# A change to a kernel

A Trainium2 kernel in Tile for eight cores. Each change is traced through the code before it is run; then its result is given, and at the end why.

## The inputs

From the reference program:

~~~python
D_MODEL = 1024
BATCH = 1
SEQ = 512
DEPTH = 2
N_A_LAYERS = DEPTH // 2
N_B_LAYERS = DEPTH - N_A_LAYERS
CONV_KERNEL = 31
HEAD_DIM = 64
N_HEADS = D_MODEL // HEAD_DIM
DILATED_GROUPS = ((128, 1), (512, 4), (2048, 16))
N_DGROUPS = len(DILATED_GROUPS)
GROUP_WIDTH = N_HEADS * HEAD_DIM
BLOCK = 128
ROPE_THETA = 10000.0
N_EXPERT_GROUPS = 4
EXPERTS_PER_GROUP = 4
N_EXPERTS = N_EXPERT_GROUPS * EXPERTS_PER_GROUP
TOP_K_INNER = 2
D_EXPERT = D_MODEL // 2
EPS = 1e-6
kernel_name = "yoco_conformer_dilated_attn_hmoe"
_drawn_inputs = setup_float32
def setup_float32(seed: int = 0) -> dict:
    key = jax.random.key(0)
    ks = jax.random.split(key, 24)
    f32 = jnp.float32
    D = D_MODEL
    def nrm(k, shape, fan_in):
        return jax.random.normal(k, shape, f32) * (fan_in ** -0.5)
    def gain(k, shape):
        return 1.0 + 0.05 * jax.random.normal(k, shape, f32)
    def bias(k, shape):
        return 0.02 * jax.random.normal(k, shape, f32)
    return {
        "x": jax.random.normal(ks[0], (BATCH, SEQ, D), f32),
        "a_norm": gain(ks[1], (N_A_LAYERS, D)),
        "a_w_in": nrm(ks[2], (N_A_LAYERS, D, 2 * D), D),
        "a_b_in": bias(ks[3], (N_A_LAYERS, 2 * D)),
        "a_w_dw": nrm(ks[4], (N_A_LAYERS, CONV_KERNEL, D), CONV_KERNEL),
        "a_b_dw": bias(ks[5], (N_A_LAYERS, D)),
        "a_ln_g": gain(ks[6], (N_A_LAYERS, D)),
        "a_ln_b": bias(ks[7], (N_A_LAYERS, D)),
        "a_w_out": nrm(ks[8], (N_A_LAYERS, D, D), D),
        "a_b_out": bias(ks[9], (N_A_LAYERS, D)),
        "kv_norm": gain(ks[10], (D,)),
        "w_kv": nrm(ks[11], (D, 2 * N_DGROUPS * GROUP_WIDTH), D),
        "b_norm": gain(ks[12], (N_B_LAYERS, D)),
        "b_w_q": nrm(ks[13], (N_B_LAYERS, D, N_DGROUPS * GROUP_WIDTH), D),
        "b_w_o": nrm(ks[14], (N_B_LAYERS, GROUP_WIDTH, D), GROUP_WIDTH),
        "ffn_norm": gain(ks[15], (DEPTH, D)),
        "router_group": nrm(ks[16], (DEPTH, D, N_EXPERT_GROUPS), D),
        "router_expert": nrm(ks[17], (DEPTH, N_EXPERT_GROUPS, D, EXPERTS_PER_GROUP), D),
        "w_gate": nrm(ks[18], (DEPTH, N_EXPERTS, D, D_EXPERT), D),
        "w_up": nrm(ks[19], (DEPTH, N_EXPERTS, D, D_EXPERT), D),
        "w_down": nrm(ks[20], (DEPTH, N_EXPERTS, D_EXPERT, D), D_EXPERT),
        "final_norm": gain(ks[21], (D,)),
    }
def setup_float32(seed=0):
    import zlib
    import numpy as np
    out = dict(_drawn_inputs(seed))
    spreads = {}
    factors = {'kv_norm': 3.571, 'b_norm': 8.0}
    for name, (base, spread) in spreads.items():
        noise = np.random.default_rng([zlib.crc32(name.encode()), seed]).standard_normal(out[name].shape)
        drawn = base * np.exp(spread * noise) if base else spread * noise
        out[name] = __import__('jax').numpy.asarray(drawn.astype(out[name].dtype))
    for name, factor in factors.items():
        out[name] = (out[name] * factor).astype(out[name].dtype)
    return out
def setup_inputs():
    return {k: jnp.asarray(v).astype(jnp.bfloat16) for k, v in setup_float32(0).items()}
~~~

## The kernel

This version passes the check below. Parts that the changes do not touch are left out, as marked.

~~~python
import ml_dtypes
import numpy as np
import concourse.bass as bass
from concourse import mybir
from contextlib import ExitStack
F16 = mybir.dt.float16
BF = mybir.dt.bfloat16
F32 = mybir.dt.float32
F32R = mybir.dt.float32r
I32 = mybir.dt.int32
ALU = mybir.AluOpType
AF = mybir.ActivationFunctionType
# ... lines 13 to 16 left out
def input_shard_spec():
    c8 = ("core_a", "core_b", "hbm")
    return {
        "a_w_dw": (None, None, c8),
        "a_b_dw": (None, c8),
# ... lines 22 to 25 left out
CW = {}
def _consts():
# ... lines 28 to 44 left out
        ("l2", (i[:, None] < 64) & (t[:, None] < t[None, :])),
        ("ones2", np.repeat(i[:, None] < 64, 128, axis=1)),
        ("sel", sel.reshape(128, 512)),
        ("blk", np.repeat(i[:, None] // 32 == np.arange(4)[None, :], 2, axis=1)),
        ("none", none), ("diag", diag), ("prev", prev), ("diag2", diag), ("m4", m4),
        ("diagT", diag.T), ("prevT", prev.T), ("m4T", m4.T),
    ]
    off = 0
    for n, a in parts:
        CW[n] = (off, a.shape[1])
        off += a.shape[1]
    big = np.concatenate([np.asarray(a, np.float32) for _, a in parts], 1).astype(ml_dtypes.bfloat16)
    pos = np.arange(512, dtype=np.float32)
    inv = (np.float32(10000.0) ** (-np.arange(0, 64, 2, dtype=np.float32) / np.float32(64))).astype(np.float32)
    ang = (pos[:, None] * inv[None, :]).astype(np.float32)
    cos, sin = np.cos(ang).T, np.sin(ang).T
    cs = np.concatenate([np.concatenate([cos] * 4, 0), np.concatenate([sin, -sin, sin, -sin], 0)], 1)
    return np.eye(128, dtype=np.float32).astype(ml_dtypes.bfloat16), big, cs.astype(np.float32)
def kernel(tc, ins, outs):
# ... lines 64 to 69 stand in the diff
    P = es.enter_context(tc.sbuf_pool(name="pers", bufs=1))
    PS = es.enter_context(tc.psum_pool(name="ps", bufs=7))
    PW = es.enter_context(tc.psum_pool(name="pw", bufs=1))
    pa = tc.sbuf_pool(name="pa", bufs=1, side="right")
    PA = pa
    pa = PA.__enter__()
    def ps(dt=F32, n=512):
        return PS.tile([128, n], dt, tag="ps", name="ps")
    def dump(name, ap, shape, dt=F32):
        if DBG is None:
            return
        d = DBG(name, shape, dt)
        SP.dma_start(out=d[:], in_=ap)
    def after(inst, dep):
        tc.add_manual_dep(inst.ins, dep.ins.name, mybir.DependencyInfo(mybir.DependencyClass.Sync, mybir.DependencyReason.DATA))
        return inst
    def rsqrt_bits(y, t, v):
        V.tensor_scalar(t.bitcast(I32), v.bitcast(I32), 1, None, op0=ALU.logical_shift_right)
        V.tensor_scalar(y.bitcast(I32), t.bitcast(I32), -1.0, float(0x5F3759DF), op0=ALU.mult, op1=ALU.add)
    def newton_col(pool, y, v, tag):
        n = y.shape[1]
        t = pool.tile([128, n], F32, tag=tag + "t", name="nt")
        hv = pool.tile([128, n], F32, tag=tag + "h", name="nh")
        rsqrt_bits(y, t[:], v)
        V.tensor_scalar(hv[:], v, -0.5, None, op0=ALU.mult)
        for _ in range(2):
            if n == 1:
                V.scalar_tensor_tensor(t[:], y, hv[:], y, ALU.mult, ALU.mult)
            else:
                V.tensor_tensor(t[:], y, y, ALU.mult)
                V.tensor_tensor(t[:], t[:], hv[:], ALU.mult)
# ... lines 101 to 121 stand in the diff
    SP.dma_start(out=sn[24:32, :], in_=ins["b_norm"][0].rearrange("(k p) -> k p", p=128))
    wout = P.tile([128, 8, 1024], BF, tag="wo", name="wout")
    wsr = ins["a_w_out"][0].rearrange("(k p) n -> p k n", p=128)
    xo = pa.tile([128, 512], BF, name="xo")
    for h in range(2):
        SP.dma_start(out=xo[64 * h:64 * h + 64, :], in_=ins["x"][0, bass.ds(pid * 64, 64), 512 * h:512 * h + 512])
    def bcast_row(src, name, pool=P):
        t = pool.tile([128, 512], BF, name=name)
        for h in range(2):
            SP.dma_start(out=t[64 * h:64 * h + 64, :], in_=src[:, 512 * h:512 * h + 512].broadcast_to([64, 512]))
        return t
    bo = bcast_row(ins["a_b_out"], "bo", pa)
    rg = P.tile([128, 4, 4, 4], BF, name="rg")
    re = P.tile([128, 2, 4, 2, 4, 4], BF, name="re")
    gj = P.tile([128, 4, 4], BF, name="gj")
    SP.dma_start(out=rg[:].rearrange("p a j g -> p a (j g)"), in_=ins["router_group"].rearrange("l (h p j) g -> p (l h) (j g)", p=128, j=4))
    SP.dma_start(out=gj[:], in_=ins["ffn_norm"].rearrange("l (h p j) -> p (l h) j", p=128, j=4))
    for l in range(2):
        SP.dma_start(out=re[:, l].rearrange("p g h j e -> p (g h) (j e)"), in_=ins["router_expert"][l].rearrange("g (h p j) e -> p (g h) (j e)", p=128, j=4))
    for q in range(4):
        SP.dma_start(out=wout[:, 2 * q:2 * q + 2, :], in_=wsr[:, 2 * q:2 * q + 2, :])
    SP.dma_start(out=cb[:], in_=nc.inline_tensor(cbig, name="k_big")[:])
    gff = [bcast_row(ins["ffn_norm"][l:l + 1, :], f"gff{l}") for l in range(2)]
    gfin = bcast_row(ins["final_norm"].rearrange("(o d) -> o d", o=1), "gfin")
    def alloc_moe(pool, l):
        return (pool.tile([128, 2, 8, 512], BF, name=f"wg{l}"), pool.tile([128, 2, 8, 512], BF, name=f"wu{l}"),
                pool.tile([128, 2, 4, 1024], BF, name=f"wd{l}"))
    def load_moe(w, l, which):
        res = []
        for j in range(2):
            for s in which:
                src = ins[("w_gate", "w_up", "w_down")[s]][l, j].rearrange("(k p) f -> p k f", p=128)
                nk = src.shape[1] // 2
                for q in range(2):
# ... lines 156 to 162 stand in the diff
    V.tensor_copy(onesr[:], onesf[:])
    ones16 = P.tile([128, 128], F16, name="ones16")
    V.memset(ones16[:], 1.0)
    wz = P.tile([128, 512], BF, name="wz")
    V.memset(wz[:], 1.0)
    identf = P.tile([128, 128], F32, name="identf")
    ident16 = P.tile([128, 128], F16, name="ident16")
    V.tensor_copy(identf[:], identb[:])
    G.tensor_copy(ident16[:], identb[:])
    iota = P.tile([128, 192, 16], F16, name="iota")
    def cc_(name):
        o, n = CW[name]
        return cb[:, o:o + n]
    wbank = PW.tile([128, 512], F32, name="wbank")
    def warm(n, dep=None):
        w = wbank
        for _ in range(n):
# ... lines 180 to 212 stand in the diff
    newton_col(pa, rstd4[:], vv[:], "n4")
# ... lines 214 to 219 stand in the diff
    csb = pa.tile([128, 8, 64], F32, name="csb")
    pgq = []
    for hf in range(2):
        cs = slice(256 * hf, 256 * hf + 256)
        pg, pq = ps(), ps()
        for k in range(8):
            T.matmul(pg[:, 0:256], lhsT=wr[:, k, 128:256], rhs=xT[:, k, cs], start=k == 0, stop=k == 7)
# ... lines 227 to 236 stand in the diff
        tg = pa.tile([128, 256], F32, tag="tg", name="tg", bufs=2)
        V.tensor_tensor(tg[:], pg[:, 0:256], rbc[:, cs], ALU.mult)
        th = pa.tile([128, 256], F32, tag="tha", name="tha", bufs=2)
# ... lines 240 to 256 stand in the diff
    V.tensor_scalar(gq[:], snT[:, 24:32], 0.125, None, op0=ALU.mult)
    pairf = P.tile([128, 128], F32, name="pairf")
    G.tensor_copy(pairf[:], cc_("pair"))
    rts = P.tile([128, 2, 2, 4, 20], F32, name="rts")
    for l in range(2):
        gb = gj[:, 2 * l:2 * l + 2, :].unsqueeze(3).broadcast_to([128, 2, 4, 4])
        G.tensor_tensor(rts[:, l, :, :, 0:4], rg[:, 2 * l:2 * l + 2], gb, ALU.mult)
        for g in range(4):
            G.tensor_tensor(rts[:, l, :, :, 4 + 4 * g:8 + 4 * g], re[:, l, g], gb, ALU.mult)
    xb = P.tile([128, 512], F32, name="xb")
    G.tensor_tensor(xb[:], xo[:], bo[:], ALU.add)
    def exchange(pairs, **kw):
        with tc.collective(replica_groups=RG, shared_outs=[d for d, _ in pairs], sems=len(pairs)) as cc:
            for (d, s), sem in zip(pairs, cc.sems):
                cc.remote_dma_broadcast_einops(d, s, remote_sem=sem, **kw)
            for (d, s), sem in zip(pairs, cc.sems):
                cc.wait_inc(sem, 16, acquire=[d])
    A2A = dict(rearrange="R p S f -> S p R f")
    AG = dict(repeat="R p f -> S p R f")
    x1 = P.tile([128, 512], F32, tag="xA", name="x1")
    with tc.sbuf_pool(name="ln", bufs=1) as L:
        cin = L.tile([128, 8, 64], F32, name="cin")
        exchange([(cin[:], csb[:])], **A2A)
        dump("cin", cin[:].rearrange("p a b -> p (a b)"), [128, 512])
        c2 = L.tile([128, 8, 128], F32R, name="c2")
        gate0 = A.activation(c2[:, :, 64:128], cin[:], AF.Square)
        V.tensor_copy(c2[:, :, 0:64], cin[:])
        pm = ps()
# ... lines 285 to 290 stand in the diff
        var = L.tile([128, 64], F32, name="var")
        warm(4, i_mu)
        V.scalar_tensor_tensor(var[:], pm[:, 64:128], 1.0 / 1024, mu2[:], ALU.mult, ALU.subtract)
        i_var = V.tensor_scalar(var[:], var[:], 0.0, 1e-6, op0=ALU.max, op1=ALU.add)
        rs = L.tile([128, 64], F32, name="rs")
        newton_col(L, rs[:], var[:], "n64")
        warm(2, i_var)
        d = L.tile([128, 8, 64], F32, name="d")
        th = L.tile([128, 8, 64], F32, name="thl")
        s = L.tile([128, 8, 64], F32, name="s")
# ... lines 301 to 314 stand in the diff
            V.tensor_tensor(slo[:, qs], s[:, qs], shi[:, qs], ALU.subtract)
            for pi, sx in enumerate((shi, slo)):
                for r in range(4 * q, 4 * q + 4):
                    for h in range(2):
                        T.matmul(px[64 * h:64 * h + 64, :], lhsT=sx[:, r, :], rhs=wout[:, r, 512 * h:512 * h + 512],
                                 start=(pi == 0 and r == 0), stop=(pi == 1 and r == 7))
# ... lines 321 to 337 stand in the diff
        A.activation(jk[:], x[:], AF.Square, accum_out=sq[:])
        pp = ps()
        T.matmul(pp[:, 0:1], lhsT=pairf[:], rhs=sq[:], start=True, stop=True)
        v = pool.tile([128, 1], F32, tag="rv", name="rv")
        V.tensor_scalar(v[:], pp[:, 0:1], 1e-6, None, op0=ALU.add)
        r = pool.tile([128, 1], F32, tag="rr", name="rr")
        newton_col(pool, r[:], v[:], "n1")
        return r
    def moe(x, xout, l, w):
        wg, wu, wd = w
        with tc.sbuf_pool(name=f"moe{l}", bufs=1, reuse_waits="tile") as M:
            jk = M.tile([128, 512], F32, tag="th", name="rjk", bufs=2)
            sq = M.tile([128, 1], F32, name="rsq")
            A.activation(jk[:], x[:], AF.Square, accum_out=sq[:])
            hT2 = M.tile([128, 4, 2, 128], F32, tag="S", name="hT2")
            hv = x[:].rearrange("p (c j) -> p j c", j=4)
            for jj in range(2):
                pt = ps()
                for j in range(2):
                    T.transpose(pt[:, 128 * j:128 * j + 128], hv[:, 2 * jj + j, :], identf[:])
                src = pt[:, 0:256].rearrange("p (j h t) -> p j h t", j=2, h=2)
                for u in range(2):
                    (V.tensor_copy if jj == 0 else A.copy)(hT2[:, 2 * jj:2 * jj + 2, :, 64 * u:64 * u + 64], src)
            pr = ps()
            T.matmul(pr[:, 0:1], lhsT=pairf[:], rhs=sq[:], start=True, stop=True)
            rv = M.tile([128, 1], F32, name="rv")
            V.tensor_scalar(rv[:], pr[:, 0:1], 1e-6, None, op0=ALU.add)
            r = M.tile([128, 1], F32, name="rr")
            newton_col(M, r[:], rv[:], "n1")
            h16 = M.tile([128, 512], F16, name="h16")
            hall = M.tile([128, 8, 512], F16, tag="hall", name="hall")
            V.scalar_tensor_tensor(h16[:], x[:], r[:], gff[l][:], ALU.mult, ALU.mult)
            pl = ps()
# ... lines 371 to 378 left out
            warm(8, i_lg)
            gm = M.tile([128, 1], F32, name="gm")
            V.tensor_reduce(gm[:], lg[:, 0:4], axis=AX.X, op=ALU.max)
# ... lines 382 to 384 left out
            V.tensor_tensor(sel[:], lg[:, 4:20].rearrange("p (g e) -> p g e", g=4), pen[:].unsqueeze(2).broadcast_to([128, 4, 4]), ALU.add)
# ... lines 386 to 389 left out
            V.tensor_scalar(nm1[:], m8[:, 0:1], -1.0, None, op0=ALU.mult)
            ngm = M.tile([128, 1], F32, name="ngm")
            V.tensor_scalar(ngm[:], gm[:], -1.0, None, op0=ALU.mult)
            ee = M.tile([128, 16], F32, name="ee")
            A.activation(ee[:], self2, AF.Exp, bias=nm1[:])
            eg = M.tile([128, 4], F32, name="eg")
            sg = M.tile([128, 1], F32, name="sg")
            A.activation(eg[:], lg[:, 0:4], AF.Exp, bias=ngm[:], accum_out=sg[:])
            gt = M.tile([128, 16], F32, name="gt")
            sw = M.tile([128, 1], F32, name="sw")
            V.scalar_tensor_tensor(gt[:], self2, m8[:, 1:2], ee[:], ALU.is_ge, ALU.mult, accum_out=sw[:])
            den = M.tile([128, 1], F32, name="den")
            V.scalar_tensor_tensor(den[:], sw[:], 2.0, sg[:], ALU.mult, ALU.mult)
            V.reciprocal(den[:], den[:])
            gl = M.tile([128, 16], F32, name="gl")
            i_gl = V.tensor_scalar(gl[:], gt[:], den[:], None, op0=ALU.mult)
            warm(4, i_gl)
            gall = M.tile([128, 8, 16], F32, name="gall")
            exchange([(gall[:], gl[:])], **AG)
            dump(f"gall{l}", gall[:].rearrange("p a b -> p (a b)"), [128, 128])
            gs = M.tile([128, 16], F16, name="gs")
            event = V.tensor_copy(gs[:].rearrange("p (r j) -> p r j", j=2), gall[:, :, bass.ds(pid * 2, 2)])
            mk = M.tile([128, 18], BF, name="mk")
            V.memset(mk[:, 16:18], 0.0)
            V.tensor_scalar(mk[:, 0:16], gs[:], 0.0, None, op0=ALU.is_gt)
            pp = ps()
# ... lines 416 to 423 stand in the diff
            yp = M.tile([128, 2, 8, 256], F16, name="yp")
            S = M.tile([128, 192, 16], F16, tag="S", name="S")
            def onehot(c0, c1, qq):
                n = c1 - c0
                V.tensor_tensor(S[:, c0:c1, :], iota[:, c0:c1, :], qq[:].unsqueeze(1).broadcast_to([128, n, 16]), ALU.is_equal)
            def body(C, add):
                nb = 1 if C == 128 else 2
                fb = 4 // nb
                hg = M.tile([128, 8, 2, C], F16, tag="hg", name="hg")
                for j4 in range(4):
                    pgs = [ps(), ps()]
                    for rr in range(8):
                        for h in range(2):
                            T.matmul(pgs[h][:, 0:2 * C], lhsT=hall[64 * h:64 * h + 64, rr, 128 * j4:128 * j4 + 128],
                                     rhs=S[64 * h:64 * h + 64, 0:C, 2 * rr:2 * rr + 2].rearrange("p c j -> p j c"), start=rr == 0, stop=rr == 7)
# ... lines 439 to 449 stand in the diff
                    for b in range(nb):
                        pg, pu = ps(), ps()
                        for wt, pd in ((wg, pg), (wu, pu)):
                            for f in range(fb):
# ... lines 454 to 510 stand in the diff
                                             rhs=yy[:, 512 * h + 256 * hc:512 * h + 256 * hc + 256],
                                             start=u == 0 and i_ == 0, stop=u == 1 and i_ == len(terms) - 1)
                        dst = yp[:, hc, rr:rr + 2, :].rearrange("p a b -> p (a b)")
                        if add:
                            V.tensor_tensor(dst, py[:], dst, ALU.add)
                        elif rr % 4 == 0:
# ... lines 517 to 535 stand in the diff
            for hc in range(2):
                for rr in range(8):
                    T.matmul(py[:, 256 * hc:256 * hc + 256], lhsT=ident16[:], rhs=yin[:, hc, rr, :], start=hc == 0 and rr == 0, stop=hc == 1 and rr == 7)
            V.tensor_tensor(xout[:], py[:], x[:], ALU.add)
        dump(f"xm{l}", xout[:], [128, 512])
# ... lines 541 to 546 stand in the diff
        V.tensor_scalar(wq[:, k, 3:9, :], wq[:, k, 3:9, :].bitcast(BF), snT[:, 16 + k:17 + k], None, op0=ALU.mult)
    x3 = P.tile([128, 512], F32, tag="xA", name="x3")
    wo = P.tile([128, 8, 1024], BF, tag="wo", name="wo")
    with tc.sbuf_pool(name="att", bufs=1, reuse_waits="tile") as M:
        def msk(name, n, rep):
            o, _ = CW[name]
            return cb[:, o:o + n].unsqueeze(1).broadcast_to([128, rep, n])
        r = rms_scale(M, x2)
        xn = M.tile([128, 512], F16, name="xn")
        V.tensor_scalar(xn[:], x2[:], r[:], None, op0=ALU.mult)
        pt = ps(F16, 512)
        for j in range(4):
            T.transpose(pt[:, 128 * j:128 * j + 128], xn[:, 128 * j:128 * j + 128], ident16[:])
        xnT = M.tile([128, 512], F16, name="xnT")
        V.tensor_copy(xnT[:], pt[:])
        xall = M.tile([128, 8, 512], F16, name="xall")
        exchange([(xall[:], xnT[:])], **AG)
        xa = xall[:].rearrange("p r (j h t) -> p r j h t", j=4, h=2)
        xph = M.tile([128, 8, 4, 128], F16, tag="big8", name="xph")
        xp = xall[:].rearrange("p r (j h i f) -> p j h f r i", j=4, h=2, f=4)
        for k in range(8):
            for p in range(4):
                e = (A.copy if p == 0 and k < 4 else G.tensor_copy)
                ev2 = e(xph[:, k, p, :].rearrange("p (r i) -> p r i", r=8), xp[:, k % 4, k // 4, p])
        wos = ins["b_w_o"][0].rearrange("(k p) n -> p k n", p=128)
        for q in range(4):
            after(SP.dma_start(out=wo[:, 2 * q:2 * q + 2, :], in_=wos[:, 2 * q:2 * q + 2, :]), ev2)
        for i_ in load_moe(mw1, 1, (0, 1, 2)):
            after(i_, ev2)
        qk = M.tile([128, 6, 512], F16, name="qk")
        ab = {}
        def rot(g):
            a, b = ab[g]
            pr = ps()
            T.matmul(pr[:], lhsT=cc_("perm"), rhs=b[:], start=True, stop=True)
            V.tensor_tensor(qk[:, g, :], pr[:], a[:], ALU.add)
        order = [0, 3, 1, 4, 2, 5]
        for n, g in enumerate(order):
            pq = ps()
            for k in range(8):
                T.matmul(pq[:], lhsT=wq[:, k, g, :], rhs=xa[:, :, k % 4, k // 4, :], start=k == 0, stop=k == 7)
            a = M.tile([128, 512], F16, tag="ra", name="ra", bufs=2)
            b = M.tile([128, 512], F16, tag="rb", name="rb", bufs=2)
            V.tensor_tensor(b[:], pq[:], ccst[:, 512:1024], ALU.mult)
            V.tensor_tensor(a[:], pq[:], ccst[:, 0:512], ALU.mult)
# ... lines 592 to 602 left out
        def max0(bp):
            bank = [ps(), ps()]
            for h in range(2):
                if bp == 0:
                    T.matmul(bank[h][:], lhsT=identb[:], rhs=cb[:, CW["none"][0]:CW["none"][0] + 512], start=True, stop=False)
                else:
                    T.matmul(bank[h][:], lhsT=identb[:], rhs=msk("prev", 256, 2), start=True, stop=False)
# ... lines 610 to 616 left out
            for h in range(2):
                V.tensor_reduce(mx0[:, 2 * bp:2 * bp + 2, h], bank[h][:].rearrange("p (u c) -> p u c", u=2), axis=AX.X, op=ALU.max)
        def max12(bp):
            bank = [ps(), ps()]
            for h in range(2):
                T.matmul(bank[h][:], lhsT=identb[:], rhs=msk("diag2", 256, 2), start=True, stop=False)
# ... lines 623 to 628 left out
            for h in range(2):
                V.tensor_reduce(mx12[:, h, 2 * bp:2 * bp + 2], bank[h][:].rearrange("p (u c) -> p u c", u=2), axis=AX.X, op=ALU.max)
        def val0(b):
            pv = ps()
            for k in range(8):
                for u in range(2):
                    T.matmul(pv[64 * u:64 * u + 64, 0:128], lhsT=xa[:, 2 * b + u, k % 4, k // 4, :], rhs=wq[:, k, 6, :], start=k == 0, stop=k == 7)
            A.copy(v0[:, b, :], pv[:, 0:128])
        def val12(p):
            pv = ps()
            for k in range(8):
                T.matmul(pv[:, 0:256], lhsT=xph[:, k, p, :], rhs=wq[:, k, 7:9, :].rearrange("p a b -> p (a b)"), start=k == 0, stop=k == 7)
            A.copy(v12[:, p, :], pv[:, 0:256])
# ... lines 642 to 655 left out
        o_, _ = CW["blk"]
        V.tensor_tensor(mxx[:].rearrange("q b h p -> q b (h p)"), mx12[:].rearrange("q h p -> q (h p)").unsqueeze(1).broadcast_to([128, 4, 8]),
                        cb[:, o_:o_ + 8].rearrange("q (b o) -> q b o", o=2)[:, :, 0:1].broadcast_to([128, 4, 8]), ALU.mult)
        pm = ps()
# ... lines 660 to 667 left out
        for h in range(2):
            V.tensor_tensor(D[:, h, 0:512].rearrange("p (b c) -> p b c", b=4), ident16[:].unsqueeze(1).broadcast_to([128, 4, 128]),
                            nm16[:, h, :].unsqueeze(2).broadcast_to([128, 4, 128]), ALU.mult)
        PT = M.tile([128, 2, 4, 512], F16, tag="big8", name="PT")
        for bi in range(4):
            bank = [ps(), ps()]
            for h in range(2):
                if bi < 2:
# ... lines 676 to 678 left out
                    T.matmul(bank[h][:], lhsT=identb[:], rhs=msk("diagT", 256, 2), start=False, stop=False)
                else:
                    T.matmul(bank[h][:], lhsT=ones16[:], rhs=D[:, h, 0:512].rearrange("p (i f) -> p f i", f=4), start=True, stop=False)
                    T.matmul(bank[h][:], lhsT=identb[:], rhs=msk(("diagT", "m4T")[bi - 2], 128, 4), start=False, stop=False)
            if bi < 2:
# ... lines 684 to 688 left out
                for h in range(2):
                    A.activation(PT[:, h, bi, :], bank[h][:], AF.Exp)
            else:
# ... lines 692 to 694 left out
                for h in range(2):
                    A.activation(PT[:, h, bi, :].rearrange("p (i f) -> p f i", f=4), bank[h][:].rearrange("p (f i) -> p f i", f=4), AF.Exp)
        pd = ps()
        n = 0
        for h in range(2):
            for b in range(4):
                terms = [PT[:, h, b // 2, 256 * (b % 2):256 * (b % 2) + 128], PT[:, h, 2, 128 * b:128 * b + 128], PT[:, h, 3, 128 * b:128 * b + 128]]
                if b:
                    k = b - 1
                    terms.append(PT[:, h, k // 2, 256 * (k % 2) + 128:256 * (k % 2) + 256])
                for i_, t_ in enumerate(terms):
                    T.matmul(pd[:, 4 * h + b:4 * h + b + 1], lhsT=t_, rhs=ones16[:, 0:1], start=i_ == 0, stop=i_ == len(terms) - 1)
                    n += 1
        po = ps()
# ... lines 709 to 724 left out
        V.tensor_tensor(D2[:], ident16[:].unsqueeze(1).broadcast_to([128, 8, 128]), rec16[:].unsqueeze(2).broadcast_to([128, 8, 128]), ALU.mult)
        pr = ps()
# ... lines 727 to 729 left out
        A.copy(rbs[:], pr[:])
# ... lines 731 to 735 left out
        px = ps()
        for rr in range(8):
            for h in range(2):
                T.matmul(px[64 * h:64 * h + 64, :], lhsT=call[:, rr, :], rhs=wo[:, rr, 512 * h:512 * h + 512], start=rr == 0, stop=rr == 7)
        V.tensor_tensor(x3[:], px[:], x2[:], ALU.add)
    dump("x3", x3[:], [128, 512])
    x4f = P.tile([128, 512], F32, tag="xB", name="x4f")
    moe(x3, x4f, 1, mw1)
    with tc.sbuf_pool(name="fin", bufs=1) as M:
        r = rms_scale(M, x4f)
        ob = M.tile([128, 512], BF, name="ob")
        V.scalar_tensor_tensor(ob[:], x4f[:], r[:], gfin[:], ALU.mult, ALU.mult)
        oall = M.tile([128, 8, 512], BF, name="oall")
        exchange([(oall[:], ob[:])], **AG)
        for h in range(2):
            (SP, A)[h].dma_start(out=out[0].rearrange("(r t) (h c) -> h t r c", r=8, h=2)[h], in_=oall[64 * h:64 * h + 64])
    es.close()
~~~

## The check

Each version is built for the chip and then run in the instruction-level simulator with its race detector on. The run must end, and the outputs must be finite and agree with the reference within bounds. A version can fail by a data race, a semaphore race, a deadlock, NaN or inf, wrong values, a read of memory that it has not written, or a refusal by the build. The simulator fills memory that was never written with NaN and refuses most reads of bytes that still belong to an earlier tile. Tile gives a tile its slot at its first write; tiles of one tag take their slots in the order in which the code first writes them, while other ready work may be reordered; a deadlock over slots is found when the kernel is built. The race detector takes semaphore waits and drains, with what follows from them, as order. Queue order serves between TensorE's matmuls and transposes, except in the row-tile case below; on another engine it does not order a compute instruction's write after an earlier compute instruction's read, whatever the distance. It also counts as data races, when nothing orders them, two engines on one PSUM bank and 32-partition quadrant, reads included; two matmuls from different row tiles of one tiling mode into one bank and quadrant; and two Pool instructions in which different Q7 cores both read or both write the same 16 partitions, the cores being counted from each operand's start partition. A wait on an engine's compute instruction covers its earlier compute instructions. Most reads of SBUF or PSUM bytes last written under another tensor's name are refused, padding included.

## Change 1, to the kernel above

~~~diff
--- before.py
+++ after.py
@@ -64,6 +64,7 @@
     nc = tc.nc
     V, A, G, T, SP = nc.vector, nc.scalar, nc.gpsimd, nc.tensor, nc.sync
     ET = mybir.EngineType
+    ENG = [ET.PE, ET.DVE, ET.Activation, ET.Pool, ET.SP]
     out = outs[0]
     eye, cbig, ccs = _consts()
     es = ExitStack()
@@ -101,21 +102,23 @@
             V.scalar_tensor_tensor(y, t[:], 1.5, y, ALU.add, ALU.mult)
     x4 = [pa.tile([128, 1024], BF, name=f"x4_{i}") for i in range(4)]
     win = pa.tile([128, 8, 256], BF, name="win")
-    sm = pa.tile([42, 128], BF, name="sm")
-    sn = pa.tile([32, 128], BF, name="sn")
+    sm = pa.tile([40, 128], BF, name="sm")
+    sn = pa.tile([34, 128], BF, name="sn")
     identb = P.tile([128, 128], BF, name="identb")
     cb = P.tile([128, cbig.shape[1]], BF, name="cb")
-    A.dma_start(out=identb[:], in_=nc.inline_tensor(eye, name="k_eye")[:])
-    for i in range(4):
-        SP.dma_start(out=x4[i][:], in_=ins["x"][0, 128 * i:128 * i + 128, :])
-    A.dma_start(out=sm[0:31, :], in_=ins["a_w_dw"][0])
-    A.dma_start(out=sm[34:42, :], in_=ins["a_norm"][0].rearrange("(k p) -> k p", p=128))
-    A.dma_start(out=sm[31:32, :], in_=ins["a_b_dw"][:, :])
     pid = nc.partition_id(engines=[ET.SP, ET.DVE])
     wsrc = ins["a_w_in"][0].rearrange("(k p) (s c) -> p k s c", p=128, s=2)
-    SP.dma_start(out=sm[32:34, :], in_=ins["a_b_in"][0].rearrange("(s c) -> s c", s=2)[:, bass.ds(pid * 128, 128)])
+    A.dma_start(out=x4[0][:], in_=ins["x"][0, 0:128, :])
+    SP.dma_start(out=x4[1][:], in_=ins["x"][0, 128:256, :])
+    A.dma_start(out=identb[:], in_=nc.inline_tensor(eye, name="k_eye")[:])
+    A.dma_start(out=sm[0:31, :], in_=ins["a_w_dw"][0])
+    A.dma_start(out=sm[32:40, :], in_=ins["a_norm"][0].rearrange("(k p) -> k p", p=128))
+    A.dma_start(out=sm[31:32, :], in_=ins["a_b_dw"][:, :])
     SP.dma_start(out=win[:, :, 128:256], in_=wsrc[:, :, 1, bass.ds(pid * 128, 128)])
     SP.dma_start(out=win[:, :, 0:128], in_=wsrc[:, :, 0, bass.ds(pid * 128, 128)])
+    SP.dma_start(out=x4[2][:], in_=ins["x"][0, 256:384, :])
+    SP.dma_start(out=x4[3][:], in_=ins["x"][0, 384:512, :])
+    SP.dma_start(out=sn[32:34, :], in_=ins["a_b_in"][0].rearrange("(s c) -> s c", s=2)[:, bass.ds(pid * 128, 128)])
     SP.dma_start(out=sn[0:8, :], in_=ins["a_ln_g"][0].rearrange("(k p) -> k p", p=128))
     SP.dma_start(out=sn[8:16, :], in_=ins["a_ln_b"][0].rearrange("(k p) -> k p", p=128))
     SP.dma_start(out=sn[16:24, :], in_=ins["kv_norm"].rearrange("(k p) -> k p", p=128))
@@ -156,7 +159,6 @@
                     res.append(SP.dma_start(out=w[s][:, j, nk * q:nk * q + nk], in_=src[:, nk * q:nk * q + nk]))
         return res
     mw0 = alloc_moe(P, 0)
-    load_moe(mw0, 0, (0, 1))
     onesf = P.tile([128, 128], F32, name="onesf")
     V.memset(onesf[:], 1.0)
     onesr = P.tile([128, 128], F32R, name="onesr")
@@ -180,33 +182,34 @@
             m = T.matmul(w[:], lhsT=wz[:, 0:128], rhs=wz[:], start=True, stop=True)
             if dep is not None:
                 after(m, dep)
-    warm(14)
-    pst = ps(BF, 128)
-    T.transpose(pst[:, 0:42], sm[:], identb[0:42, 0:42])
-    smT = P.tile([128, 42], F32, name="smT")
-    V.tensor_copy(smT[:], pst[:, 0:42])
-    dg = pa.tile([128, 31, 128], F32R, name="dg")
-    for k in range(31):
-        (V if k % 2 == 0 else G).tensor_scalar(dg[:, k, :], identf[:], smT[:, k:k + 1], 0.5, op0=ALU.mult, op1=ALU.mult)
-    hbg = P.tile([128, 1], F32, name="hbg")
-    V.tensor_scalar(hbg[:], smT[:, 33:34], 0.5, None, op0=ALU.mult)
+    warm(7)
     xT = pa.tile([128, 8, 512], F32R, name="xT")
     ssq = pa.tile([128, 4], F32, name="ssq")
     junk = pa.tile([128, 1024], BF, name="junk")
-    for i in range(4):
+    smT = P.tile([128, 40], F32, name="smT")
+    wr = pa.tile([128, 8, 256], F32R, name="wr")
+    def xtr(i):
         pt = ps(BF, 1024)
         for k in range(8):
             T.transpose(pt[:, 128 * k:128 * k + 128], x4[i][:, 128 * k:128 * k + 128], identb[:])
-        dst, src = xT[:, :, 128 * i:128 * i + 128], pt[:].rearrange("p (k c) -> p k c", k=8)
-        if i % 2 == 0:
-            V.tensor_copy(dst, src)
-        else:
-            A.copy(dst, src)
-    for i in range(4):
+        (V.tensor_copy if i % 2 == 0 else A.copy)(xT[:, :, 128 * i:128 * i + 128], pt[:].rearrange("p (k c) -> p k c", k=8))
+    xtr(0)
+    xtr(1)
+    pst = ps(BF, 128)
+    T.transpose(pst[:, 0:40], sm[:], identb[0:40, 0:40])
+    i_sm = V.tensor_copy(smT[:], pst[:, 0:40])
+    warm(3, i_sm)
+    for k in range(8):
+        V.tensor_scalar(wr[:, k, :], win[:, k, :], smT[:, 32 + k:33 + k], None, op0=ALU.mult)
+    xtr(2)
+    xtr(3)
+    for i in (0, 1, 3):
         A.activation(junk[:], x4[i][:], AF.Square, accum_out=ssq[:, i:i + 1])
-    wr = pa.tile([128, 8, 256], F32R, name="wr")
-    for k in range(8):
-        V.tensor_scalar(wr[:, k, :], win[:, k, :], smT[:, 34 + k:35 + k], None, op0=ALU.mult)
+    jk2 = pa.tile([128, 1024], BF, name="jk2")
+    V.scalar_tensor_tensor(jk2[:], x4[2][:], 1.0, x4[2][:], ALU.mult, ALU.mult, accum_out=ssq[:, 2:3])
+    dg = pa.tile([128, 31, 128], F32R, name="dg")
+    for k in range(31):
+        i_dg = G.tensor_scalar(dg[:, k, :], identf[:], smT[:, k:k + 1], 0.5, op0=ALU.mult, op1=ALU.mult)
     vv = pa.tile([128, 4], F32, name="vv")
     V.tensor_scalar(vv[:], ssq[:], 1.0 / 1024, 1e-6, op0=ALU.mult, op1=ALU.add)
     rstd4 = pa.tile([128, 4], F32, name="rstd4")
@@ -214,6 +217,12 @@
     dgr = pa.tile([128, 512], F32, name="dgr")
     for i in range(4):
         V.tensor_scalar(dgr[:, 128 * i:128 * i + 128], identf[:], rstd4[:, i:i + 1], None, op0=ALU.mult)
+    pst = ps(BF, 128)
+    T.transpose(pst[:, 0:34], sn[:], identb[0:34, 0:34])
+    snT = P.tile([128, 34], F32, name="snT")
+    V.tensor_copy(snT[:], pst[:, 0:34])
+    hbg = P.tile([128, 1], F32, name="hbg")
+    V.tensor_scalar(hbg[:], snT[:, 33:34], 0.5, None, op0=ALU.mult)
     rbc = pa.tile([128, 512], F32, name="rbc")
     up = pa.tile([128, 544], F32R, name="up")
     V.memset(up[:, 0:30].bitcast(F32), 0.0)
@@ -227,10 +236,9 @@
         for k in range(8):
             T.matmul(pq[:, 0:256], lhsT=wr[:, k, 0:128], rhs=xT[:, k, cs], start=k == 0, stop=k == 7)
         pgq.append((pg, pq))
-        if hf == 0:
-            psr = ps()
-            T.matmul(psr[:], lhsT=onesf[:], rhs=dgr[:], start=True, stop=True)
-            A.copy(rbc[:], psr[:])
+        psr = ps()
+        T.matmul(psr[:, 0:256], lhsT=onesf[:], rhs=dgr[:, cs], start=True, stop=True)
+        A.copy(rbc[:, cs], psr[:, 0:256])
     for hf in range(2):
         cs = slice(256 * hf, 256 * hf + 256)
         pg, pq = pgq[hf]
@@ -240,17 +248,13 @@
         A.activation(th[:], tg[:], AF.Tanh, bias=hbg[:], scale=0.5)
         ta = pa.tile([128, 256], F32, tag="ta", name="ta", bufs=2)
         V.tensor_tensor(ta[:], pq[:, 0:256], rbc[:, cs], ALU.mult)
-        V.tensor_scalar(ta[:], ta[:], smT[:, 32:33], None, op0=ALU.add)
+        V.tensor_scalar(ta[:], ta[:], snT[:, 32:33], None, op0=ALU.add)
         V.scalar_tensor_tensor(up[:, 30 + 256 * hf:286 + 256 * hf], th[:], 1.0, ta[:], ALU.add, ALU.mult)
         psc = ps()
         for k in range(31):
             T.matmul(psc[:, 0:256], lhsT=dg[:, k, :], rhs=up[:, 256 * hf + k:256 * hf + k + 256], start=k == 0, stop=k == 30)
         A.activation(csb[:].rearrange("p a b -> p (a b)")[:, cs], psc[:, 0:256], AF.Identity, bias=smT[:, 31:32])
-    G.iota(iota[:], [[1, 192], [0, 16]], base=1, channel_multiplier=0, allow_small_or_imprecise_dtypes=True)
-    pst = ps(BF, 128)
-    T.transpose(pst[:, 0:32], sn[:], identb[0:32, 0:32])
-    snT = P.tile([128, 32], F32, name="snT")
-    V.tensor_copy(snT[:], pst[:, 0:32])
+    after(G.iota(iota[:], [[1, 192], [0, 16]], base=1, channel_multiplier=0, allow_small_or_imprecise_dtypes=True), i_dg)
     lngb = P.tile([128, 16], F32, name="lngb")
     V.tensor_scalar(lngb[:], snT[:, 0:16], 0.5, None, op0=ALU.mult)
     gq = P.tile([128, 8], F32, name="gq")
@@ -285,6 +289,8 @@
         for r in range(8):
             T.matmul(pm[:, 0:128], lhsT=onesr[:], rhs=c2[:, r, :], start=r == 0, stop=r == 7)
         mu = L.tile([128, 64], F32, name="mu")
+        bl = L.tile([128, 8, 64], F32, name="bl")
+        G.tensor_copy(bl[:], lngb[:, 8:16].unsqueeze(2).broadcast_to([128, 8, 64]))
         i_mu = V.tensor_scalar(mu[:], pm[:, 0:64], 1.0 / 1024, None, op0=ALU.mult)
         mu2 = L.tile([128, 64], F32, name="mu2")
         V.tensor_tensor(mu2[:], mu[:], mu[:], ALU.mult)
@@ -301,14 +307,15 @@
         shi = L.tile([128, 8, 64], F16, name="shi")
         slo = L.tile([128, 8, 64], F16, name="slo")
         px = ps()
+        i_d = V.tensor_tensor(d[:], cin[:], mu[:].unsqueeze(1).broadcast_to([128, 8, 64]), ALU.subtract)
+        for r in range(8):
+            G.tensor_scalar(d[:, r, :], d[:, r, :], lngb[:, r:r + 1], None, op0=ALU.mult)
         for q in range(2):
             qs = slice(4 * q, 4 * q + 4)
-            i_d = V.tensor_tensor(d[:, qs], cin[:, qs], mu[:].unsqueeze(1).broadcast_to([128, 4, 64]), ALU.subtract)
-            V.tensor_tensor(d[:, qs], d[:, qs], rs[:].unsqueeze(1).broadcast_to([128, 4, 64]), ALU.mult)
+            i_d = V.tensor_tensor(d[:, qs], d[:, qs], rs[:].unsqueeze(1).broadcast_to([128, 4, 64]), ALU.mult)
+            V.tensor_tensor(d[:, qs], d[:, qs], bl[:, qs], ALU.add)
             if q == 0:
-                warm(5, i_d)
-            for r in range(4 * q, 4 * q + 4):
-                V.tensor_scalar(d[:, r, :], d[:, r, :], lngb[:, r:r + 1], lngb[:, 8 + r:9 + r], op0=ALU.mult, op1=ALU.add)
+                warm(4, i_d)
             A.activation(th[:, qs], d[:, qs], AF.Tanh)
             V.scalar_tensor_tensor(s[:, qs], th[:, qs], 1.0, d[:, qs], ALU.add, ALU.mult)
             A.copy(shi[:, qs], s[:, qs])
@@ -321,17 +328,12 @@
         V.tensor_tensor(x1[:], px[:], xb[:], ALU.add)
     dump("x1", x1[:], [128, 512])
     PA.__exit__(None, None, None)
-    for i_ in load_moe(mw0, 0, (2,)):
+    for i_ in load_moe(mw0, 0, (0, 1)):
         after(i_, gate0)
     PB = es.enter_context(tc.sbuf_pool(name="pb", bufs=1, side="right", reuse_waits="tile"))
     wq = PB.tile([128, 8, 9, 128], F16, name="wq")
     mw1 = alloc_moe(PB, 1)
     ccst = P.tile([128, 1024], F32, name="ccst")
-    qsrc = ins["b_w_q"][0].rearrange("(k p) (g c) -> p k g c", p=128, g=3)
-    ksrc = ins["w_kv"].rearrange("(k p) (g c) -> p k g c", p=128, g=6)
-    for g in range(9):
-        src = qsrc[:, :, g, bass.ds(pid * 128, 128)] if g < 3 else ksrc[:, :, g - 3, bass.ds(pid * 128, 128)]
-        after(SP.dma_start(out=wq[:, :, g, :].bitcast(BF), in_=src), gate0)
     def rms_scale(pool, x):
         jk = pool.tile([128, 512], F32, tag="rjk", name="rjk")
         sq = pool.tile([128, 1], F32, tag="rsq", name="rsq")
@@ -416,8 +418,13 @@
             T.matmul(pp[:, 0:18], lhsT=cc_("l2"), rhs=mk[:], start=True, stop=False)
             for sft in range(1, 9):
                 T.matmul(pp[:, 2 * sft:18], lhsT=cc_("ones2"), rhs=mk[:, 0:18 - 2 * sft], start=False, stop=sft == 8)
-            cnt = M.tile([128, 1], I32, name="cnt")
+            cnt = M.tile([128, 1], F32, name="cnt")
             V.tensor_reduce(cnt[:], pp[:, 16:18], axis=AX.X, op=ALU.max)
+            cq = M.tile([128, 2], F32, name="cq")
+            cidx = M.tile([128, 1], I32, name="cidx")
+            V.tensor_scalar(cq[:, 0:1], cnt[:], 192.5, None, op0=ALU.is_gt)
+            V.tensor_scalar(cq[:, 1:2], cnt[:], 160.5, cq[:, 0:1], op0=ALU.is_gt, op1=ALU.add)
+            V.tensor_scalar(cidx[:], cnt[:], 128.5, cq[:, 1:2], op0=ALU.is_gt, op1=ALU.add)
             q = M.tile([128, 16], F16, name="q")
             i_q = V.scalar_tensor_tensor(q[:], pp[:, 0:16], 1.0, mk[:, 0:16], ALU.add, ALU.mult)
             warm(4, i_q)
@@ -439,11 +446,16 @@
                     A.copy(hg[:, j4].rearrange("p j c -> p (j c)"), pgs[0][:, 0:2 * C])
                     V.tensor_copy(hg[:, 4 + j4].rearrange("p j c -> p (j c)"), pgs[1][:, 0:2 * C])
                 sgt = M.tile([128, 16, 64], F16, tag="sgt", name="sgt")
-                y16 = M.tile([128, 2, 1024], F16, tag="y16", name="y16")
-                gsl = M.tile([128, 3], F32, tag="gsl", name="gsl")
-                if C == 192:
+                X = C - 128
+                Sg_ = M.tile([128, 192, 16], F16, tag="Sg", name="Sg")
+                Sg = Sg_[0:64]
+                V.tensor_tensor(Sg[:, 0:C, :], S[0:64, 0:C, :], gs[0:64].unsqueeze(1).broadcast_to([64, C, 16]), ALU.mult)
+                pt2 = ps(F16, 1024)
+                jobs = [(pt2[:, 64 * o:64 * o + 64], Sg[:, 0:128, o]) for o in range(16)]
+                if X:
                     sgb = M.tile([128, 8, 64], F16, tag="sgb", name="sgb")
-                    yb = M.tile([128, 1024], F16, tag="yb", name="yb")
+                    pt3 = ps(F16, 512)
+                    jobs += [(pt3[X * j:X * j + X, 64 * rr:64 * rr + 64], Sg[:, 128:C, 2 * rr + j]) for j in range(2) for rr in range(8)]
                 hids = []
                 for j in range(2):
                     hid = M.tile([128, 4, C], F16, tag="hid", name="hid", bufs=2)
@@ -454,57 +466,45 @@
                                 for k in range(8):
                                     T.matmul(pd[:, C * f:C * f + C], lhsT=wt[:, j, k, 128 * (fb * b + f):128 * (fb * b + f) + 128],
                                              rhs=hg[:, k, j, :], start=k == 0, stop=k == 7)
+                                if not (j == 0 and wt is wg):
+                                    for _ in range(6 if nb == 1 else (3 if X == 0 else 5)):
+                                        if jobs:
+                                            o_, i_ = jobs.pop(0)
+                                            T.transpose(o_, i_, ident16[0:64, 0:64])
                         n = C * fb
                         th = M.tile([128, 512], F32, tag="th", name="th", bufs=2)
                         A.activation(th[:, 0:n], pg[:, 0:n], AF.Tanh, scale=0.5)
                         V.scalar_tensor_tensor(th[:, 0:n], th[:, 0:n], 1.0, pg[:, 0:n], ALU.add, ALU.mult)
                         V.tensor_tensor(hid[:, fb * b:fb * b + fb].rearrange("p a b -> p (a b)"), th[:, 0:n], pu[:, 0:n], ALU.mult)
                     hids.append(hid)
-                pgl = ps()
-                for j in range(2):
-                    for rr in range(8):
-                        T.matmul(pgl[:, j:j + 1], lhsT=S[0:64, 0:128, 2 * rr + j], rhs=gs[0:64, 2 * rr + j:2 * rr + j + 1], start=rr == 0, stop=rr == 7)
-                pt2 = ps(F16, 1024)
-                for o in range(16):
-                    T.transpose(pt2[:, 64 * o:64 * o + 64], S[0:64, 0:128, o], ident16[0:64, 0:64])
-                V.tensor_copy(gsl[:, 0:2], pgl[:, 0:2])
+                assert not jobs
                 A.copy(sgt[:].rearrange("p a c -> p (a c)"), pt2[:])
-                if C == 192:
-                    pgl = ps()
-                    for j in range(2):
-                        for rr in range(8):
-                            T.matmul(pgl[64 * j:64 * j + 64, 0:1], lhsT=S[0:64, 128:192, 2 * rr + j], rhs=gs[0:64, 2 * rr + j:2 * rr + j + 1], start=rr == 0, stop=rr == 7)
-                    V.tensor_copy(gsl[:, 2:3], pgl[:, 0:1])
-                    pt2 = ps(F16, 1024)
-                    for rr in range(8):
-                        for j in range(2):
-                            T.transpose(pt2[64 * j:64 * j + 64, 64 * rr:64 * rr + 64], S[0:64, 128:192, 2 * rr + j], ident16[0:64, 0:64])
-                    A.copy(sgb[:].rearrange("p a c -> p (a c)"), pt2[:, 0:512])
-                def scale(h, dst, src, col):
-                    if h == 0:
-                        A.activation(dst, src, AF.Copy, scale=gsl[:, col:col + 1])
-                    else:
-                        V.tensor_scalar(dst, src, gsl[:, col:col + 1], None, op0=ALU.mult)
+                if X:
+                    A.copy(sgb[0:2 * X].rearrange("p a c -> p (a c)"), pt3[0:2 * X, :])
+                y16 = M.tile([128, 3, 1024], F16, tag="Sg", name="y16")
+                yb = y16[:, 2]
+                def evac(h, dst, src):
+                    (A.copy if h == 0 else V.tensor_copy)(dst, src)
                 for j in range(2):
                     for h in range(2):
                         py = ps()
                         for f in range(4):
                             T.matmul(py[:], lhsT=hids[j][:, f, 0:128], rhs=wd[:, j, f, 512 * h:512 * h + 512], start=f == 0, stop=f == 3)
-                        scale(h, y16[:, j, 512 * h:512 * h + 512], py[:], j)
-                if C == 192:
+                        evac(h, y16[:, j, 512 * h:512 * h + 512], py[:])
+                if X:
                     for h in range(2):
                         py = ps()
                         for f in range(4):
                             for j in range(2):
-                                T.matmul(py[64 * j:64 * j + 64, :], lhsT=hids[j][:, f, 128:192], rhs=wd[:, j, f, 512 * h:512 * h + 512], start=f == 0, stop=f == 3)
-                        scale(h, yb[:, 512 * h:512 * h + 512], py[:], 2)
+                                T.matmul(py[X * j:X * j + X, :], lhsT=hids[j][:, f, 128:C], rhs=wd[:, j, f, 512 * h:512 * h + 512], start=f == 0, stop=f == 3)
+                        evac(h, yb[0:2 * X, 512 * h:512 * h + 512], py[0:2 * X, :])
                 for hc in range(2):
                     for rr in range(0, 8, 2):
                         py = ps()
                         for u in range(2):
                             terms = [(sgt[:, 2 * (rr + u) + j, :], y16[:, j]) for j in range(2)]
-                            if C == 192:
-                                terms.append((sgb[:, rr + u, :], yb[:]))
+                            if X:
+                                terms.append((sgb[0:2 * X, rr + u, :], yb[0:2 * X]))
                             for i_, (lt, yy) in enumerate(terms):
                                 for h in range(2):
                                     T.matmul(py[64 * h:64 * h + 64, 256 * u:256 * u + 256], lhsT=lt,
@@ -517,19 +517,20 @@
                             A.copy(dst, py[:])
                         else:
                             V.tensor_copy(dst, py[:])
-            reg = nc.values_load(cnt[0:1, 0:1], min_val=0, max_val=512)
+            reg = nc.values_load(cidx[0:1, 0:1], min_val=0, max_val=3)
+            tc.switch_hint({e: reg for e in ENG}, 4, f"moe{l}")
             onehot(0, 128, q)
-            with tc.If(reg > 128) as cmp:
-                onehot(128, 192, q)
-                body(192, False)
-            with cmp.Else():
-                body(128, False)
-            with tc.If(reg > 192):
-                qq = M.tile([128, 16], F16, name="qq")
-                for c in range(3):
-                    V.tensor_scalar(qq[:], q[:], -192.0 - 128.0 * c, None, op0=ALU.add)
-                    onehot(0, 128, qq)
-                    body(128, True)
+            for arm in tc.Switch({e: reg for e in ENG}, 4, f"moe{l}"):
+                C = (128, 160, 192, 192)[arm]
+                if arm:
+                    onehot(128, C, q)
+                body(C, False)
+                if arm == 3:
+                    qq = M.tile([128, 16], F16, name="qq")
+                    for c in range(3):
+                        V.tensor_scalar(qq[:], q[:], -192.0 - 128.0 * c, None, op0=ALU.add)
+                        onehot(0, 128, qq)
+                        body(128, True)
             yin = M.tile([128, 2, 8, 256], F16, tag="hall", name="yin")
             exchange([(yin[:, hc], yp[:, hc]) for hc in range(2)], **A2A)
             py = ps()
@@ -541,6 +542,13 @@
         return event
     x2 = P.tile([128, 512], F32, tag="xB", name="x2")
     ev = moe(x1, x2, 0, mw0)
+    for i_ in load_moe(mw0, 0, (2,)):
+        after(i_, ev)
+    qsrc = ins["b_w_q"][0].rearrange("(k p) (g c) -> p k g c", p=128, g=3)
+    ksrc = ins["w_kv"].rearrange("(k p) (g c) -> p k g c", p=128, g=6)
+    for g in range(9):
+        src = qsrc[:, :, g, bass.ds(pid * 128, 128)] if g < 3 else ksrc[:, :, g - 3, bass.ds(pid * 128, 128)]
+        after(SP.dma_start(out=wq[:, :, g, :].bitcast(BF), in_=src), ev)
     after(SP.dma_start(out=ccst[:], in_=nc.inline_tensor(ccs, name="k_cs")[:]), ev)
     for k in range(8):
         V.tensor_scalar(wq[:, k, 0:3, :], wq[:, k, 0:3, :].bitcast(BF), gq[:, k:k + 1], None, op0=ALU.mult)
~~~

### Trace

1. Hunks in order.
 - ENG: a list of five engines.
 - Input loads: `sm` goes from 42 to 40 rows, `sn` from 32 to 34; `a_b_in` moves to `sn[32:34]`, `a_norm` to `sm[32:40]`; the x4 loads are spread over two queues.
 - The early `load_moe(mw0, 0, (0, 1))` is removed.
 - Front end: `warm(7)`, `xtr`, `smT` of 40 columns, `jk2`, and `dg` all on Pool.
 - `snT` (34 columns) moves up and `hbg` moves down.
 - `rbc` is filled in halves through `psr[:, 0:256]`.
 - `ta` takes its bias from `snT[:, 32:33]`; iota gets a manual dependency on `i_dg`.
 - LayerNorm tail: `bl` and Pool scaling of `d`.
 - After `PA.__exit__`: `load_moe(mw0, 0, (2,))` becomes `(0, 1)`, and the wq loads leave.
 - moe: `cnt` becomes F32; `cq` and `cidx` are new.
 - Body: tag `Sg`, transposes interleaved as `jobs`, `y16` of three planes on tag `Sg`, X = C - 128.
 - If/Else becomes a four-arm Switch.
 - After `moe(x1, x2, 0, mw0)`: loads of `mw0` part 2 and of wq, behind `ev`.

2. Is every row of `sm` and `sn` written before its transpose? `sm`: rows 0–30 `a_w_dw`, 31 `a_b_dw`, 32–39 `a_norm`, 40 in all. `sn`: four blocks of 8 rows fill 0–31, then `sn[32:34, :]`. Both are complete. `wr` reads `smT[:, 32 + k:33 + k]`, columns 32 to 39, which hold `a_norm`. The gate half of `a_b_in` is its second row, so `snT[:, 33:34]` suits `hbg` and column 32 suits `ta`. The numbers agree.

3. Is `ssq` full before `vv`? The ScalarE loop covers i = 0, 1, 3; `V.scalar_tensor_tensor(jk2[:], ..., accum_out=ssq[:, 2:3])` covers 2. All four columns are written.

4. `rbc` halves: hf = 0 fills columns 0–255 and hf = 1 columns 256–511, each from `dgr[:, cs]`. The second loop reads `rbc[:, cs]` after both. Live banks at that point: four from `pgq`, plus a `psr` each, within seven slots.

5. LayerNorm: `bl` is a copy of `lngb[:, 8:16]` broadcast over 64. New arithmetic: (cin - mu)·g, then ·rs, then +b; the old was (cin - mu)·rs·g + b. These are equal up to rounding. The Pool operands `d`, `lngb` and `bl` are all SBUF, so the Trainium skill's rule that GpSimd cannot touch PSUM is kept. The `d` accesses on VectorE and Pool go through one tile, so Tile orders them.

6. Arm index: `cq[:, 0]` = cnt > 192.5; `cq[:, 1]` adds cnt > 160.5; `cidx` adds cnt > 128.5. cnt = 100 gives 0, 150 gives 1, 180 gives 2, 300 gives 3, matching C = (128, 160, 192, 192). At cnt = 192 arm 2 covers exactly 192 slots. The I32 output is written in SBUF from small exact values.

7. Do the jobs run out? C = 128: nb = 1, fb = 4; popping groups are (j0, wu), (j1, wg), (j1, wu), 3·4 = 12 visits with 6 each, 72 against 16 jobs. C = 160: nb = 2, fb = 2, 2·2·3 = 12 visits with 5 each, 60 against 32. C = 192 is the same. `assert not jobs` holds. The bank for `pd` at C = 160 uses 320 columns, at 192 it uses 384; both fit 512.

8. Slots for tag `Sg`: 192·16·2 = 6144 bytes; `y16` is 3·1024·2 = 6144 bytes. `y16` is first written after the last read of `Sg_`, the transposes, all of which are issued earlier in code. The wait is satisfiable, since the transposes need neither `y16` nor anything after it. PSUM: `pt2` and `pt3` stay live through the gate/up phase with `pg`, `pu` and one more pair at most, six banks of seven.

9. Partial planes at X = 32: `py[X * j:X * j + X, :]` writes rows 0–31 and 32–63; `evac` copies `py[0:2 * X, :]` to `yb[0:64]`; the read is `yb[0:2 * X]`. `sgb[0:64]` comes from `pt3[0:64, :]`, whose two 32-row blocks over 8·64 columns are written by 16 transposes. No unwritten rows here. Output starts 0 and 32 are quadrant starts, which the Trainium skill requires for column tiles.

10. Who writes `wd` of `mw0` before its first read? `mw0 = alloc_moe(P, 0)` makes three tiles: wg0, wu0, wd0. In the old code `for i_ in load_moe(mw0, 0, (2,)): after(i_, gate0)` stood after `PA.__exit__` and before the call. That line now reads `load_moe(mw0, 0, (0, 1))`, loading only `w_gate` and `w_up`. The remaining writer is
 `ev = moe(x1, x2, 0, mw0)`
 `for i_ in load_moe(mw0, 0, (2,)): after(i_, ev)`
 and it comes after the whole moe has been traced.

11. Does moe read it inside? `wg, wu, wd = w`, and body issues `T.matmul(py[:], lhsT=hids[j][:, f, 0:128], rhs=wd[:, j, f, 512 * h:512 * h + 512], ...)` in every Switch arm, for j = 0, 1, f = 0..3, h = 0, 1. For j = 0, f = 0, h = 0 this reads `wd0[:, 0, 0, 0:512]`, and no earlier instruction has written any byte of wd0.

12. Could the later DMA run first, since `ev` is the early copy into `gs`? `after(i_, ev)` adds only a lower bound. Tile derives dependencies from code order through access history: the matmul is an earlier reader and the DMA a later writer, so the edge is write-after-read and holds the DMA back until the matmuls are done. Nothing makes the matmul wait for the DMA. Layer 1 is unlike this: `load_moe(mw1, 1, (0, 1, 2))` is traced before `moe(x3, x4f, 1, mw1)`. The omitted moe lines (371–378, 382–384, 386–389) are unchanged, and the old code needed its load outside moe, so they are no evidence of another writer.

13. The moved wq loads: readers are the `V.tensor_scalar(wq[...])` lines that follow them in code, so their order is right. `gq` is written long before. Only wd0 has its load behind its use.

14. Weighing. The front end, arm index, job counts and Sg slot all close. The read of wd0 does not: it occurs in all four arms of layer 0, on every schedule, on a tile without a preceding write, and the tile would not even have a slot at that point. The forecast is that the version fails by a read of memory never written, in layer 0's down-projection; a build refusal of the same read is the nearest alternative.

Verdict before the run: it reads memory that it has not written, or goes out of bounds (chance of passing: 3 in 100).

### Result

The version read memory that it had not written, or went out of bounds.

~~~text
concourse.bass_interp.WorkerFailure: Worker process crashed during simulation: 1 (exit code 1), 2 (exit code 1), 3 (exit code 1), 4 (exit code 1), 5 (exit code 1), 6 (exit code 1), 7 (exit code 1), 8 (exit code 1)
Worker 1 raised RuntimeError: Attempt to read data for sbuf tensor wd0_164 (id: 26) accessed memory that's uninitialized
(The other workers' errors are in this exception's `raised`, and on stderr.)
~~~

## Trying a fix

Steps 10 and 11 found this. Worker 1's tensor `wd0_164` (id: 26) is the `wd0` tile that `body` reads; its only load follows the `moe` call. All three parts of `mw0` must be loaded before that call, so part 2 joins the load behind `gate0`.

~~~diff
--- before.py
+++ after.py
@@ -329,5 +329,5 @@
     dump("x1", x1[:], [128, 512])
     PA.__exit__(None, None, None)
-    for i_ in load_moe(mw0, 0, (0, 1)):
+    for i_ in load_moe(mw0, 0, (0, 1, 2)):
         after(i_, gate0)
     PB = es.enter_context(tc.sbuf_pool(name="pb", bufs=1, side="right", reuse_waits="tile"))
@@ -543,6 +543,4 @@
     x2 = P.tile([128, 512], F32, tag="xB", name="x2")
     ev = moe(x1, x2, 0, mw0)
-    for i_ in load_moe(mw0, 0, (2,)):
-        after(i_, ev)
     qsrc = ins["b_w_q"][0].rearrange("(k p) (g c) -> p k g c", p=128, g=3)
     ksrc = ins["w_kv"].rearrange("(k p) (g c) -> p k g c", p=128, g=6)
~~~

The four DMAs into `wd0` now precede its matmuls in the code, so Tile makes each matmul wait for its bytes. They cover both j and all four f. The tile was already reserved in pool `P`, so no space is added, and `gate0` was the gate of this load before the change. The risk is a fault that the crash hid: the 160-slot arm, the shared tag `Sg`, or the later wq loads. None shows in the printed lines. Chance of passing: 80 in 100.

The patched version passed the check.

The pass confirms the cure, though it was not run on a chip. Given up is the part of the change that held this load behind `ev`. "must be loaded before that call" is too strong: a load traced inside `moe`, after `event` and before `body`, would also precede the reads. `wd0` gets its slot at its first write. No run tested another hunk alone.

## Why change 1 failed

The rule is that Tile draws dependencies in code order: a read waits only for writes that the code places before it, and a manual dependency adds a wait to the later load and none to the readers. The rule about unwritten memory comes from the check's text; the order comes from the code. In the kernel before the change, `load_moe(mw0, 0, (2,))` stood ahead of the call.

A chip would be harmed too: by the code, layer 0 would multiply by whatever those SBUF bytes held (not run).

The trace in hindsight. The forecast was right, and by the real cause. Steps 10 to 12 decided it. The result settles the doubt about `wd0`; the patched version's pass shows in the simulator that the remaining hunks, the `Sg` slots and the arms that were taken among them, held together for these inputs.

To carry over. When a weight load is moved later to be held behind an instruction inside a helper, check that the load is also traced before the helper's first read of that tile, since a manual dependency only delays the load and makes no reader wait.
